# A change to a kernel

A Trainium2 kernel in raw Bass. Each change is traced through the code before it is run; then its result is given, and at the end why.

## The inputs

From the reference program:

~~~python
D_MODEL = 1024
BATCH = 1
SEQ = 1024
DEPTH = 1
D_MIX = D_MODEL
MLA_HEADS = 8
QK_NOPE = 64
QK_ROPE = 32
V_HEAD = 64
Q_LORA = 256
KV_LORA = 128
ROPE_THETA = 10000.0
Q_BLOCK = 128
SG_HEADS = 8
SG_HEAD_DIM = 64
SG_CHUNK = 128
N_EXPERTS = 32
TOP_K = 4
D_EXPERT = D_MODEL
SWIGLU_LIMIT = 7.0
SWIGLU_ALPHA = 1.702
MOE_BLOCK = 128
D_PLE = 256
EPS = 1e-6
IN_COLS = Q_LORA + KV_LORA + QK_ROPE + 2 * SG_HEADS * SG_HEAD_DIM
MLA_WIDTH = MLA_HEADS * V_HEAD
SG_WIDTH = SG_HEADS * SG_HEAD_DIM
kernel_name = "hymba_mla_sgmlp_moe_sandwich_ple"
_drawn_inputs = setup_inputs
def setup_inputs(seed: int = 0) -> dict:
    key = jax.random.key(seed)
    ks = jax.random.split(key, 32)
    f32 = jnp.float32
    def nrm(k, shape, scale):
        return jax.random.normal(k, shape, f32) * scale
    def gain(k, shape):
        return 1.0 + 0.05 * jax.random.normal(k, shape, f32)
    L = DEPTH
    return {
        "x": nrm(ks[0], (BATCH, SEQ, D_MODEL), 1.0),
        "p": nrm(ks[1], (DEPTH, BATCH, SEQ, D_PLE), 1.0),
        "positions": jnp.broadcast_to(jnp.arange(SEQ, dtype=jnp.int32), (BATCH, SEQ)),
        "attn_pre_g": gain(ks[2], (L, D_MODEL)),
        "w_in": nrm(ks[3], (L, D_MODEL, IN_COLS), D_MODEL ** -0.5),
        "q_norm_g": gain(ks[4], (L, Q_LORA)),
        "w_uq": nrm(ks[5], (L, Q_LORA, MLA_HEADS, QK_NOPE + QK_ROPE), Q_LORA ** -0.5),
        "kv_norm_g": gain(ks[6], (L, KV_LORA)),
        "w_ukv": nrm(ks[7], (L, KV_LORA, MLA_HEADS, QK_NOPE + V_HEAD), KV_LORA ** -0.5),
        "sg_norm_g": gain(ks[8], (L, SG_HEADS, SG_HEAD_DIM)),
        "w_spatial": nrm(ks[9], (L, SG_HEADS, SG_CHUNK, SG_CHUNK), SG_CHUNK ** -0.5),
        "b_spatial": 1.0 + 0.1 * jax.random.normal(ks[10], (L, SG_HEADS, SG_CHUNK), f32),
        "mla_out_g": gain(ks[11], (L, MLA_WIDTH)),
        "sg_out_g": gain(ks[12], (L, SG_WIDTH)),
        "w_out": nrm(ks[13], (L, D_MIX, D_MODEL), D_MIX ** -0.5),
        "attn_post_g": gain(ks[14], (L, D_MODEL)),
        "ffn_pre_g": gain(ks[15], (L, D_MODEL)),
        "w_router": nrm(ks[16], (L, D_MODEL, N_EXPERTS), D_MODEL ** -0.5),
        "b_router": nrm(ks[17], (L, N_EXPERTS), 0.01),
        "w_gate_up": nrm(ks[18], (L, N_EXPERTS, D_MODEL, 2 * D_EXPERT), D_MODEL ** -0.5),
        "b_gate_up": nrm(ks[19], (L, N_EXPERTS, 2 * D_EXPERT), 0.02),
        "w_down": nrm(ks[20], (L, N_EXPERTS, D_EXPERT, D_MODEL), D_EXPERT ** -0.5),
        "b_down": nrm(ks[21], (L, N_EXPERTS, D_MODEL), 0.02),
        "ffn_post_g": gain(ks[22], (L, D_MODEL)),
        "w_ple_gate": nrm(ks[23], (L, D_MODEL, D_MODEL), D_MODEL ** -0.5),
        "b_ple_gate": nrm(ks[24], (L, D_MODEL), 0.02),
        "w_ple_proj": nrm(ks[25], (L, D_PLE, D_MODEL), D_PLE ** -0.5),
        "ple_norm_g": gain(ks[26], (L, D_MODEL)),
    }
def setup_inputs(seed=0):
    import zlib
    import numpy as np
    out = dict(_drawn_inputs(seed))
    spreads = {}
    factors = {'b_gate_up': 4.318, 'b_down': 4.939, 'b_ple_gate': 8.0}
    for name, (base, spread) in spreads.items():
        noise = np.random.default_rng([zlib.crc32(name.encode()), seed]).standard_normal(out[name].shape)
        drawn = base * np.exp(spread * noise) if base else spread * noise
        out[name] = __import__('jax').numpy.asarray(drawn.astype(out[name].dtype))
    for name, factor in factors.items():
        out[name] = (out[name] * factor).astype(out[name].dtype)
    return out
~~~

## The kernel

This version passes the check below. Parts that the changes do not touch are left out, as marked.

~~~python
from contextlib import ExitStack
import numpy as np
import concourse.bass as bass
from concourse import mybir
ALU = mybir.AluOpType
ACT = mybir.ActivationFunctionType
AX = mybir.AxisListType
F32 = mybir.dt.float32
F32R = mybir.dt.float32r
I32 = mybir.dt.int32
U32 = mybir.dt.uint32
P = 128
D = 1024
SEQ = 1024
T = SEQ // P
KD = D // P
H = 8
NOPE, ROPE, VH = 64, 32, 64
HR = ROPE // 2
QK = NOPE + ROPE
QL, KVL = 256, 128
QC = QL // P
A_COLS = QL + KVL + ROPE
SGW = 512
IN_COLS = A_COLS + 2 * SGW
HC = SGW // H
E = 32
TOPK = 4
F = 1024
KF = F // P
DP = 256
KP = DP // P
# ... lines 33 to 38 stand in the diff
PI_A = 6.28125
PI_B = float(TWO_PI - PI_A)
ROUND = 1.5 * 2.0 ** 23
R_MAX = 3.1415925
CT = 320
CH = -(-CT // P)
REGION = -(-SEQ // CT) * CT
MORE = TOPK * SEQ // (CT + 1)
MAX_ITEMS = E + MORE
TAB = MAX_ITEMS + 1
WIDTHS = (128, 136, 144, 160, 176, 200, 256, 320)
EMPTY = 1 << 20
N_UNITS = 12
GU_UNITS = 8
RAW = 6
Y_BANKS = (0, 1, 4)
class Chain:
    def __init__(self, m, eng, own):
# ... lines 57 to 62 left out
class Buffers:
    def __init__(self, nc, ctx):
        def sb(name, shape, dt=F32):
            return ctx.enter_context(nc.sbuf_tensor(name, shape, dt))
        self.sem = lambda name: ctx.enter_context(nc.semaphore(name))
# ... lines 68 to 73 left out
        self.h_rows = nc.dram_tensor("h_rows", [SEQ, D], F32).ap()
        self.choice_list = nc.dram_tensor("choice_list", [E * REGION, 2], I32).ap()
        self.y_choices = nc.dram_tensor("y_choices", [SEQ * TOPK, D], F32).ap()
        self.ps = ctx.enter_context(nc.psum_tensor("ps", [P, 8, 512], F32))
        xa = sb("xa", [P, T * D])
        self.xa = xa
        self.x_sb = xa[:, :].rearrange("p (t d) -> p t d", t=T)
        self.za = xa[:, 0:T * A_COLS].rearrange("p (t c) -> p t c", t=T)
        self.qT = xa[0:QK, :].rearrange("p (h s) -> p h s", h=H)
        self.junk = sb("junk", [P, D])
        self.ident = sb("ident", [P, P])
        self.causal = sb("causal", [P, P])
        self.before = sb("before", [P, P])
        self.ones = sb("ones", [P, P])
        self.gains = sb("gains", [P, 20])
        self.stat = sb("stat", [P, 160])
        self.eps = sb("eps", [P, 1])
# ... lines 91 to 97 left out
        self.b_sp = sb("b_sp", [P, H])
# ... lines 99 to 103 left out
        self.bias_cols = sb("bias_cols", [P, 2 * KF + KD, E])
        self.bias_now = sb("bias_now", [P, 2 * KF + KD])
        self.idx_next = sb("idx_next", [P, CH, 2], I32)
        self.idx_now = sb("idx_now", [P, CH, 2], I32)
        self.mix_s = self.stat[:, 128:128 + 2 * T]
        self.g_x, self.g_q, self.g_kv = self.gains[:, 0:8], self.gains[:, 8:10], self.gains[:, 10:11]
        self.g_mix = self.gains[:, 11:19]
    def open_early(self, nc, ctx):
# ... lines 112 to 116 left out
        self.w_in = ring[:, 0:n_in].rearrange("p (k n) -> p k n", k=KD)
        self.w_uq = ring[:, n_in:n_in + 1536].rearrange("p (k n) -> p k n", k=QC)
        self.w_ukv = ring[:, 13056:14080].rearrange("p (h n) -> p h n", h=H)
# ... lines 120 to 125 left out
        self.w_spT = ring[:, 8192:9216].rearrange("p (h s) -> p h s", h=H)
        self.w_sp = ring[:, 9216:10240].rearrange("p (h s) -> p h s", h=H)
        self.sg_g = ring[:, 18176:18688]
        self.w_out = ring[:, 12288:20480].rearrange("p (k n) -> p k n", k=KD)
        self.o_sb = ring[:, 20480:24576].rearrange("p (t c) -> p t c", t=T)
# ... lines 131 to 141 left out
        self.xT = work[:, 0:8192].rearrange("p (k s) -> p k s", k=KD)
        self.kT = work[0:QK, 0:8192].rearrange("p (h s) -> p h s", h=H)
        self.mixT = work[:, 0:8192].rearrange("p (k s) -> p k s", k=KD)
        self.u_sg = work[:, 8192:12288].rearrange("p (t c) -> p t c", t=T)
        self.v_sg = work[:, 12288:16384].rearrange("p (t c) -> p t c", t=T)
    def bank(self, i, rows=P):
        return self.ps[0:rows, i, :]
def columns(vector, k):
    return vector.rearrange("l (k p) -> p (l k)", k=k)
def on_all(vector):
    return vector.rearrange("l n -> (l n)").partition_broadcast(P)
def rope(v, step, x1, x2, cos, sin, tmp, signal=None):
    step(v.tensor_tensor(tmp[0], x1, cos, ALU.mult))
    step(v.tensor_tensor(tmp[1], x2, sin, ALU.mult))
    step(v.tensor_tensor(tmp[2], x2, cos, ALU.mult))
    step(v.tensor_tensor(tmp[3], x1, sin, ALU.mult))
    step(v.tensor_tensor(x1, tmp[0], tmp[1], ALU.subtract))
    step(v.tensor_tensor(x2, tmp[2], tmp[3], ALU.add), signal)
def input_projection(nc, m, x, positions, attn_pre_g, w_in, q_norm_g, w_uq, kv_norm_g, w_ukv, sg_norm_g, b_spatial,
                     mla_out_g, sg_out_g, b_router, b_gate_up, b_down):
    with ExitStack() as ctx:
        sem = m.sem
# ... lines 164 to 170 stand in the diff
        w_in_dve = sem("w_in_dve")
        biasT_psum = sem("biasT_psum")
        biasT_copied = sem("biasT_copied")
# ... lines 174 to 180 stand in the diff
        sines = sem("sines")
        z_psum = sem("z_psum")
        z_latent = sem("z_latent")
        z_gated = sem("z_gated")
        root_latent = sem("root_latent")
        latent_ready = sem("latent_ready")
        v_root = sem("v_root")
        v_gelu_squares = sem("v_gelu_squares")
        v_squared = sem("v_squared")
        latent_squares = sem("latent_squares")
        latentT_psum = sem("latentT_psum")
        latentT_copied = sem("latentT_copied")
# ... lines 193 to 199 stand in the diff
        v_squares = m.ring[:, 18688:18688 + SGW]
        eps = m.eps[:, :]
        n_bias = 2 * KF + KD
# ... lines 203 to 216 stand in the diff
        @block.gpsimd
        def _(pool):
            g = nc.gpsimd
            step = Chain(m, pool, m.pool_step)
            pool.dma_start(m.g_x, columns(attn_pre_g, KD)).then_inc(small_loaded, 16)
            pool.dma_start(m.posi[:, :], positions.rearrange("b (t p) -> p (b t)", p=P)).then_inc(small_loaded, 16)
            pool.dma_start(m.g_q, columns(q_norm_g, QC)).then_inc(small_loaded, 16)
            pool.dma_start(m.g_kv, columns(kv_norm_g, 1)).then_inc(small_loaded, 16)
            pool.dma_start(m.g_mix[:, 0:4], columns(mla_out_g, 4)).then_inc(small_loaded, 16)
            pool.dma_start(m.g_mix[:, 4:8], columns(sg_out_g, 4)).then_inc(small_loaded, 16)
            pool.dma_start(m.b_sp[:, :], b_spatial.rearrange("l h t -> t (l h)")).then_inc(small_loaded, 16)
            pool.dma_start(m.b_r[:, :], on_all(b_router)).then_inc(small_loaded, 16)
            step(g.memset(m.eps[:, :], EPS))
            step(g.memset(m.ident[:, :], 0.0))
            step(g.affine_select(out=m.ident[:, :], in_=m.ident[:, :], compare_op=ALU.not_equal, fill=1.0, base=0,
                                 pattern=[[-1, P]], channel_multiplier=1), consts_ready)
            inv = (np.float32(1.0) / np.power(np.float32(THETA), np.arange(0, ROPE, 2, dtype=np.float32)
                                              / np.float32(ROPE))).astype(np.float32)
            for i in range(HR):
                step(g.memset(m.invf[:, i:i + 1], float(inv[i])), consts_ready)
            step(g.memset(m.causal[:, :], 0.0))
            step(g.affine_select(out=m.causal[:, :], in_=m.causal[:, :], compare_op=ALU.is_ge, fill=NEG, base=0,
                                 pattern=[[-1, P]], channel_multiplier=1))
            step(g.memset(m.ones[:, :], 1.0))
            step(g.affine_select(out=m.before[:, :], in_=m.ones[:, :], compare_op=ALU.is_gt, fill=0.0, base=0,
                                 pattern=[[1, P]], channel_multiplier=-1))
            step(g.iota(m.choice_ids[:, :, :, 0], pattern=[[P, T], [0, TOPK]], base=0, channel_multiplier=1))
            step(g.iota(m.choice_ids[:, :, :, 1], pattern=[[P * TOPK, T], [1, TOPK]], base=0,
                        channel_multiplier=TOPK))
            step(g.memset(m.idx_next[:, :, :], EMPTY))
            pool.wait_ge(small_loaded, 8 * 16)
            pool.wait_ge(w_mid_loaded, 3 * 16)
            for k in range(QC):
                step(g.tensor_scalar(m.w_uq[:, k, :], m.w_uq[:, k, :], m.g_q[:, k:k + 1], None, ALU.mult))
            step(g.tensor_scalar(m.w_ukv, m.w_ukv, m.g_kv, None, ALU.mult))
        @block.scalar
# ... lines 253 to 275 stand in the diff
                step(s.activation(m.u_sg[:, t, :], m.bank(b + 1), ACT.Gelu_apprx_tanh, scale=ms[:, t:t + 1]), z_gated)
                if t >= 1:
                    act.wait_ge(v_squared, t)
                step(s.activation(v_squares, m.v_sg[:, t, :], ACT.Square), v_gelu_squares)
                act.wait_ge(latent_squares, t + 1)
                step(s.activation(lat[:, t, 0:1], lat[:, t, 0:1], ACT.Sqrt, scale=1.0 / QL, bias=eps))
                step(s.activation(lat[:, t, 1:2], lat[:, t, 1:2], ACT.Sqrt, scale=1.0 / KVL, bias=eps), root_latent)
                act.wait_ge(v_squared, t + 1)
                step(s.activation(sgs[:, t, :], sgs[:, t, :], ACT.Sqrt, scale=1.0 / HC, bias=eps), v_root)
        @block.vector
# ... lines 286 to 298 stand in the diff
            r0, r1 = m.rtmp[0][:, :, :], m.rtmp[1][:, :, :]
            wide = [P, T, HR]
            step(v.tensor_tensor(r0, m.posf[:, :].unsqueeze(2).broadcast_to(wide),
                                 m.invf[:, :].unsqueeze(1).broadcast_to(wide), ALU.mult))
            step(v.tensor_scalar(r1, r0, float(1.0 / TWO_PI), ROUND, ALU.mult, ALU.add))
            step(v.tensor_scalar(r1, r1, ROUND, None, ALU.subtract))
# ... lines 305 to 330 stand in the diff
                for a, b, c in ((0, QL, 0), (QL, QL + KVL, 1)):
                    step(v.tensor_tensor_reduce(out=m.small_row[:, 0:b - a], in0=m.za[:, t, a:b], in1=m.za[:, t, a:b],
                                                scale=1.0, scalar=0.0, op0=ALU.mult, op1=ALU.add,
                                                accum_out=lat[:, t, c:c + 1]), latent_squares if c else None)
                rope(v, step, m.za[:, t, QL + KVL:QL + KVL + HR], m.za[:, t, QL + KVL + HR:A_COLS], m.cosb[:, t, :],
                     m.sinb[:, t, :], [r[:, t, :] for r in m.rtmp])
                dve.wait_ge(v_gelu_squares, t + 1)
                step(v.tensor_reduce(out=sgs[:, t, :], in_=v_squares.rearrange("p (h c) -> p h c", h=H), op=ALU.add,
                                     axis=AX.X), v_squared)
                dve.wait_ge(root_latent, t + 1)
                step(v.reciprocal(lat[:, t, :], lat[:, t, :]))
                step(v.tensor_scalar(m.za[:, t, 0:QL], m.za[:, t, 0:QL], lat[:, t, 0:1], None, ALU.mult))
                step(v.tensor_scalar(m.za[:, t, QL:QL + KVL], m.za[:, t, QL:QL + KVL], lat[:, t, 1:2], None,
                                     ALU.mult), latent_ready)
                dve.wait_ge(v_root, t + 1)
                step(v.reciprocal(sgs[:, t, :], sgs[:, t, :]))
                grouped = m.v_sg[:, t, :].rearrange("p (h c) -> p h c", h=H)
                step(v.tensor_tensor(grouped, grouped, sgs[:, t, :].unsqueeze(2).broadcast_to([P, H, HC]), ALU.mult))
                step(v.tensor_tensor(m.v_sg[:, t, :], m.v_sg[:, t, :], m.sg_g, ALU.mult))
                if t >= 1:
                    latentT_copy(t - 1)
            latentT_copy(T - 1)
        @block.tensor
        def _(pe):
            mm, tr = nc.tensor.matmul, nc.tensor.transpose
            pe.wait_ge(consts_ready, 1)
            def transpose_biases(i):
                pe.wait_ge(biases_loaded, 32)
                for c in range(16 * i, min(16 * i + 16, n_bias)):
# ... lines 360 to 385 stand in the diff
            for t in range(T):
# ... lines 387 to 396 stand in the diff
                                  m.w_in[:, k, a:b], start=(k == 0), stop=(k == KD - 1))
                last.then_inc(z_psum, 1)
            transpose_latents(T - 1)
def attention_operands(nc, m, w_spatial):
    with ExitStack() as ctx:
        sem = m.sem
        w_sp_loaded = sem("w_sp_loaded")
        w_spT_psum = sem("w_spT_psum")
        w_spT_copied = sem("w_spT_copied")
        w_spT_masked = sem("w_spT_masked")
        q_psum = sem("q_psum")
        q_copied = sem("q_copied")
        q_roped = sem("q_roped")
        qT_psum = sem("qT_psum")
        qT_act = sem("qT_act")
        qT_dve = sem("qT_dve")
        kv_psum = sem("kv_psum")
        kv_act = sem("kv_act")
# ... lines 415 to 418 left out
        q_row = m.ring[:, 20480:20480 + 2 * H * QK].rearrange("p (b h c) -> p b h c", b=2, h=H)
        half = H // 2
        kv_jobs = [("k", h, s) for h in range(H) for s in range(2)] + [("v", t, 0) for t in range(T)]
# ... lines 422 to 425 left out
        def _(pool):
            g = nc.gpsimd
            step = Chain(m, pool, m.pool_step)
            for h in range(H):
# ... lines 430 to 464 left out
        def _(dve):
            v = nc.vector
            step = Chain(m, dve, m.dve_step)
            for t in range(T + 1):
                if t < T:
                    dve.wait_ge(q_copied, 2 * (t + 1))
                    q = q_row[:, t % 2, :, :]
                    turn = [P, H, HR]
# ... lines 473 to 475 left out
                if t >= 1:
                    dve.wait_ge(qT_psum, t)
                    step(v.tensor_copy(m.qT[:, half:H, (t - 1) * P:t * P], m.bank(5, QK).rearrange(
# ... lines 479 to 486 left out
            for h in range(H):
# ... lines 488 to 492 left out
        def _(pe):
            mm, tr = nc.tensor.matmul, nc.tensor.transpose
            pe.wait_ge(w_sp_loaded, 16)
            for i in range(2):
                for h in range(4):
                    last = tr(m.bank(6 + i)[:, h * P:(h + 1) * P], m.w_sp[:, 4 * i + h, :], m.ident[:, :])
                last.then_inc(w_spT_psum, 1)
            for t in range(T + 1):
# ... lines 501 to 509 left out
                if t >= 1:
# ... lines 511 to 514 left out
                    for h in range(H):
                        last = tr(m.bank(4 + h // half, QK)[:, (h % half) * P:(h % half + 1) * P],
# ... lines 517 to 528 left out
                last.then_inc(kv_psum, 1)
            pe.wait_ge(w_spT_masked, 2)
            for h in range(H):
                if h >= 4:
                    pe.wait_ge(sg_gated, h - 3)
                mm(m.bank(h % 4), m.w_spT[:, h, :], m.v_sg[:, :, h * HC:(h + 1) * HC], start=True,
                   stop=True).then_inc(sg_psum, 1)
def attention(nc, m, w_out, w_out_loaded, w_out_scaled):
    with ExitStack() as ctx:
        sem = m.sem
        empty_ready = sem("empty_ready")
        cleared = sem("cleared")
        scores_psum = sem("scores_psum")
        max_ready = sem("max_ready")
        probs_ready = sem("probs_ready")
        pT_psum = sem("pT_psum")
        pT_act = sem("pT_act")
        pT_dve = sem("pT_dve")
# ... lines 547 to 553 stand in the diff
        nmax, rsum, rinv = m.stat[:, 96:100], m.stat[:, 100:104], m.stat[:, 104:108]
        def wide(n):
            return sum(i >= 4 for _, i in jobs[:n])
        @block.sync
        def _(sp):
            wo = w_out.rearrange("l (k p) n -> p (l k) n", p=P)
            for k in range(0, KD, 4):
                sp.dma_start(m.w_out[:, k:k + 4, :], wo[:, k:k + 4, :]).then_inc(w_out_loaded, 16)
            sp.wait_ge(empty_ready, 1)
            sp.dma_start(m.choice_list.rearrange("(p c) o -> p (c o)", p=P), empty).then_inc(cleared, 16)
            sp.wait_ge(cleared, 16)
        @block.gpsimd
        def _(pool):
            g = nc.gpsimd
            step = Chain(m, pool, m.pool_step)
            step(g.memset(empty, EMPTY), empty_ready)
            pool.wait_ge(w_out_loaded, 32)
            for k in range(KD):
# ... lines 572 to 574 left out
        def _(act):
            s = nc.scalar
            step = Chain(m, act, m.act_step)
            def mix_square(row, c):
                step(s.activation(squares, row, ACT.Square, accum_out=m.mix_s[:, c:c + 1]), m.mix_squares)
            for n in range(N + 1):
                if n < N:
                    w = (jobs[n][1] + 1) * P
                    act.wait_ge(max_ready, n + 1)
                    if n >= 2:
                        act.wait_ge(pT_psum, n - 1)
                    if n >= 4:
                        act.wait_ge(o_ready, n - 3)
                    step(s.activation(m.probs[:, n % 2, 0:w], m.ps[:, 2 * (n % 2):2 * (n % 2) + 2, :].rearrange(
                        "p b c -> p (b c)")[:, 0:w], ACT.Exp, bias=nmax[:, n % 4:n % 4 + 1], scale=SCALE,
                        accum_out=rsum[:, n % 4:n % 4 + 1]), probs_ready)
                if n >= 1:
                    l = n - 1
                    w = min(4, jobs[l][1] + 1) * P
                    act.wait_ge(pT_psum, l + 1)
                    if l >= 2:
                        act.wait_ge(o_psum, l - 1)
                    step(s.activation(m.probsT[:, l % 2, 0:w], m.bank(4)[:, 0:w], ACT.Copy), pT_act)
                if n % T == T // 2:
# ... lines 599 to 607 stand in the diff
            step = Chain(m, dve, m.dve_step)
            for n in range(N + 2):
                if n < N:
                    i = jobs[n][1]
                    w = (i + 1) * P
                    s = m.ps[:, 2 * (n % 2):2 * (n % 2) + 2, :].rearrange("p b c -> p (b c)")
                    dve.wait_ge(scores_psum, n + 1)
                    if n >= 4:
                        dve.wait_ge(probs_ready, n - 3)
                    step(v.tensor_tensor(s[:, w - P:w], s[:, w - P:w], m.causal[:, :], ALU.add))
                    step(v.reduce_max(nmax[:, n % 4:n % 4 + 1], s[:, 0:w], AX.X))
                    step(v.tensor_scalar(nmax[:, n % 4:n % 4 + 1], nmax[:, n % 4:n % 4 + 1], -SCALE, None, ALU.mult),
                         max_ready)
                l = n - 1
                if 0 <= l < N and jobs[l][1] >= 4:
                    w = (jobs[l][1] - 3) * P
                    dve.wait_ge(pT_psum, l + 1)
                    if l >= 2:
# ... lines 626 to 628 left out
                if l >= 0:
                    h, i = jobs[l]
                    dve.wait_ge(probs_ready, l + 1)
                    step(v.reciprocal(rinv[:, l % 4:l % 4 + 1], rsum[:, l % 4:l % 4 + 1]))
                    dve.wait_ge(o_psum, l + 1)
                    step(v.tensor_scalar(m.o_sb[:, i, h * VH:(h + 1) * VH], m.bank(6 + l % 2)[:, 0:VH],
                                         rinv[:, l % 4:l % 4 + 1], None, ALU.mult), o_ready)
        @block.tensor
        def _(pe):
            mm, tr = nc.tensor.matmul, nc.tensor.transpose
            for n in range(-1, N + 1):
                if n + 1 < N:
                    l = n + 1
                    h, i = jobs[l]
# ... lines 643 to 649 left out
                if 0 <= n < N:
                    i = jobs[n][1]
# ... lines 652 to 656 left out
                    for j in range(i + 1):
                        last = tr(m.bank(4 + j // 4)[:, (j % 4) * P:(j % 4 + 1) * P],
                                  m.probs[:, n % 2, j * P:(j + 1) * P], m.ident[:, :])
                    last.then_inc(pT_psum, 1)
                if n >= 1:
                    l = n - 1
                    h, i = jobs[l]
# ... lines 664 to 672 left out
def output_and_router(nc, m, x, w_out_scaled, attn_post_g, ffn_pre_g, w_router):
    with ExitStack() as ctx:
        sem = m.sem
# ... lines 676 to 704 left out
        eps = m.eps[:, :]
        ys, xs = m.stat[:, 16:20], m.stat[:, 20:24]
# ... lines 707 to 729 left out
        def _(sp):
# ... lines 731 to 734 left out
            for t in range(T):
                sp.dma_start(m.x_sb[:, t, :], x_t[:, t, :]).then_inc(m.x_loaded[t], 16)
# ... lines 737 to 756 left out
        def _(act):
            s = nc.scalar
            step = Chain(m, act, m.act_step)
            step(s.activation(mix_s, mix_s, ACT.Sqrt, scale=1.0 / SGW, bias=eps), mix_root)
# ... lines 761 to 766 left out
            for t in range(T):
                act.wait_ge(y_psum, t + 1)
                b = 2 + 2 * (t % 2)
                step(s.activation(m.junk[:, :], m.ps[:, b:b + 2, :].rearrange("p b c -> p (b c)"), ACT.Square,
                                  accum_out=ys[:, 0:1]))
                step(s.activation(ys[:, 1:2], ys[:, 0:1], ACT.Sqrt, scale=1.0 / D, bias=eps), y_root)
                act.wait_ge(x1_ready, t + 1)
                step(s.activation(m.junk[:, :], m.x_sb[:, t, :], ACT.Square, accum_out=xs[:, 0:1]))
                step(s.activation(xs[:, 1:2], xs[:, 0:1], ACT.Sqrt, scale=1.0 / D, bias=eps), x1_root)
# ... lines 776 to 784 left out
        def _(dve):
# ... lines 786 to 788 left out
            step(v.reciprocal(mix_s, mix_s))
            def mix_norm(t):
                step(v.tensor_scalar(m.o_sb[:, t, :], m.o_sb[:, t, :], mix_s[:, t:t + 1], None, ALU.mult))
# ... lines 792 to 804 left out
            for t in range(T):
                b = 2 + 2 * (t % 2)
                dve.wait_ge(y_root, t + 1)
                step(v.reciprocal(ys[:, 2:3], ys[:, 1:2]))
# ... lines 809 to 812 left out
                step(v.tensor_tensor(m.x_sb[:, t, :], m.x_sb[:, t, :], y, ALU.add), x1_ready)
                dve.wait_ge(x1_root, t + 1)
                step(v.reciprocal(xs[:, 2:3], xs[:, 1:2]))
                if t >= 2:
                    dve.wait_ge(h_stored[t % 2], 16 * (t // 2))
                step(v.scalar_tensor_tensor(m.h_row[:, t % 2, :], m.x_sb[:, t, :], xs[:, 2:3], m.ffn_g, ALU.mult,
# ... lines 819 to 843 left out
            step(v.reciprocal(gate_sum, gate_sum))
# ... lines 845 to 883 left out
        def _(pe):
            mm, tr = nc.tensor.matmul, nc.tensor.transpose
            def transpose_mix(t):
# ... lines 887 to 890 left out
                for k in range(KD):
                    src = m.o_sb if k < 4 else m.u_sg
                    last = tr(m.bank(k // 4)[:, (k % 4) * P:(k % 4 + 1) * P],
                              src[:, t, (k % 4) * P:(k % 4 + 1) * P], m.ident[:, :])
                last.then_inc(mixT_psum, 1)
            def transpose_h(t):
# ... lines 897 to 902 left out
                for k in range(KD):
                    last = tr(m.bank(6 + k // 4)[:, (k % 4) * P:(k % 4 + 1) * P],
# ... lines 905 to 956 left out
def experts(nc, m, late, w_gate_up, w_down, p, w_ple_gate, w_ple_proj):
    with ExitStack() as ctx:
        sem = m.sem
        def sb(name, shape, dt=F32):
            return ctx.enter_context(nc.sbuf_tensor(name, shape, dt))
        unit_loaded = [sem(f"unit_loaded{r}") for r in range(RAW)]
# ... lines 963 to 965 left out
        rows_gathered = sem("rows_gathered")
# ... lines 967 to 983 left out
        raw = [sb(f"raw{r}", [P, KD, 256]) for r in range(RAW)]
        rows = sb("rows", [P, CH, D])
# ... lines 986 to 990 left out
        yT = sb("yT", [P, 3, CT])
        y_out = sb("y_out", [P, CH, D])
        block = ctx.enter_context(nc.Block())
        def class_of(eng, i):
            return eng.value_load(m.items[0:1, bass.ds(i + TAB, 1)], min_val=0, max_val=len(WIDTHS))
        def unit_used(eng, i, u):
            if u >= GU_UNITS:
                eng.wait_ge(down_psum, i * KD + 2 * (u - GU_UNITS) + 3)
            else:
                eng.wait_ge(gate_psum if u % 2 == 0 else up_psum, i * KF + u - u % 2 + 2)
        @block.sync
        def _(sp):
            def load_unit(u, expert):
                if u < GU_UNITS:
                    src = w_gate_up.rearrange("l e (k p) n -> (l e) p k n", p=P)
                    c = (u // 2) * 256 + (u % 2) * F
                else:
                    src = w_down.rearrange("l e (k p) n -> (l e) p k n", p=P)
# ... lines 1009 to 1017 stand in the diff
                after = sp.value_load(m.items[0:1, bass.ds(i + 1, 1)], min_val=0, max_val=E - 1)
                for u in range(RAW, N_UNITS + RAW):
                    unit_used(sp, i, u - RAW)
                    load_unit(u % N_UNITS, this if u < N_UNITS else after)
            with sp.Fori(0, KD) as i:
                load_item(i)
                sp.dma_start(late.w_gate[:, bass.ds(i, 1), :], w_ple_gate.rearrange(
# ... lines 1025 to 1034 stand in the diff
            sp.sem_inc(m.mark, 1)
        @block.gpsimd
        def _(pool):
            def load_index(item):
                whole = CT // P
                first = pool.value_load(m.items[0:1, bass.ds(item + 2 * TAB, 1)], min_val=0, max_val=E * REGION - CT)
                pool.dma_start(m.idx_next[:, 0:whole, :], m.choice_list[bass.ds(first, whole * P), :].rearrange(
                    "(c p) o -> p c o", p=P)).then_inc(index_loaded, 16)
                pool.dma_start(m.idx_next[0:CT - whole * P, whole, :],
                               m.choice_list[bass.ds(first + whole * P, CT - whole * P), :]
                               ).then_inc(index_loaded, 16)
            def gather():
                for c in range(CH):
                    pool.indirect_dma_start(rows[:, c, :], None, m.h_rows,
                                            bass.IndirectOffsetOnAxis(m.idx_next[:, c, 0:1], 0),
                                            bounds_check=SEQ - 1, oob_is_err=False).then_inc(rows_gathered, 16)
            pool.wait_ge(m.list_written, 16 * T * TOPK)
            load_index(0)
            pool.wait_ge(cleared, 1)
# ... lines 1054 to 1056 left out
            with pool.Fori(0, MAX_ITEMS) as i:
                with pool.If(class_of(pool, i) > 0):
                    pool.wait_ge(rows_gathered, i * (16 * CH) + 16 * CH)
# ... lines 1060 to 1069 left out
                    for c in range(CH):
# ... lines 1071 to 1073 left out
                    pool.wait_ge(y_stored, i * (16 * CH) + 16 * CH)
                    pool.sem_inc(y_free, 1)
        @block.scalar
        def _(act):
# ... lines 1078 to 1094 left out
            with act.Fori(0, MAX_ITEMS) as i:
                cls = class_of(act, i)
                with act.If(cls > 0):
                    for n in by_width(act, cls):
                        for pair in range(KF // 2):
# ... lines 1100 to 1102 left out
                            s.activation(sig[:, :, 0:n], gate[:, :, 0:n], ACT.Sigmoid,
                                         scale=ALPHA).then_inc(sigmoid_ready, 1)
# ... lines 1105 to 1110 left out
        def _(dve):
# ... lines 1112 to 1122 left out
            with dve.Fori(0, MAX_ITEMS) as i:
                cls = class_of(dve, i)
                with dve.If(cls > 0):
                    for n in by_width(dve, cls):
                        expert = dve.value_load(m.items[0:1, bass.ds(i, 1)], min_val=0, max_val=E - 1)
                        dve.wait_ge(down_read, i * KD + 2)
                        v.tensor_copy(m.bias_now[:, :], m.bias_cols[:, :, bass.ds(expert, 1)].rearrange(
# ... lines 1130 to 1157 left out
        def _(pe):
            tr = nc.tensor.transpose
            def product(bank, u, c, x, ks, n):
                for k in ks:
                    last = nc.tensor.matmul(bank[:, 0:n], raw[u % RAW][:, k, c * P:(c + 1) * P], x[:, k, 0:n],
                                            start=(k == 0), stop=(k == KD - 1))
                return last
            def unit_here(i, u):
                pe.wait_ge(unit_loaded[u % RAW], i * (16 * N_UNITS // RAW) + 16 * (u // RAW + 1))
            def transpose_rows(k):
                for c in range(CH):
                    r = min(P, CT - c * P)
                    last = tr(m.bank(2 + k % 2)[:, c * P:c * P + r], rows[0:r, c, k * P:(k + 1) * P],
                              m.ident[0:r, 0:r])
                last.then_inc(rowsT_psum, 1)
            def transpose_out(i, e, n):
# ... lines 1174 to 1176 left out
                for c in range(-(-n // P)):
                    r = min(P, n - c * P)
                    last = tr(m.bank(Y_BANKS[c], r)[:, (e % 4) * P:(e % 4 + 1) * P], yT[:, e % 3, c * P:c * P + r],
# ... lines 1180 to 1182 left out
            pe.wait_ge(rows_gathered, 16 * CH)
# ... lines 1184 to 1189 left out
            with pe.Fori(0, MAX_ITEMS) as i:
                cls = pe.snap(class_reg)
                with pe.If(cls > 0):
                    for n in by_width(pe, cls):
# ... lines 1194 to 1214 left out
                        pe.wait_ge(rows_gathered, i * (16 * CH) + 32 * CH)
# ... lines 1216 to 1231 left out
class LateWeights:
    def __init__(self, nc, ctx, m):
        both = ctx.enter_context(nc.sbuf_tensor("late_weights", [P, KD * D + KP * D + T * DP], F32))
        self.loaded = m.sem("late_loaded")
        self.w_gate = both[:, 0:KD * D].rearrange("p (k n) -> p k n", k=KD)
        self.w_proj = both[:, KD * D:(KD + KP) * D].rearrange("p (k n) -> p k n", k=KP)
        self.p_sb = both[:, (KD + KP) * D:].rearrange("p (t d) -> p t d", t=T)
def combine_and_embed(nc, m, late, ffn_post_g, b_ple_gate, ple_norm_g, out):
    with ExitStack() as ctx:
        sem = m.sem
        def sb(name, shape):
            return ctx.enter_context(nc.sbuf_tensor(name, shape, F32))
# ... lines 1244 to 1264 left out
        post_g, gate_b, norm_g = (sb(n, [P, D]) for n in ("post_g_row", "gate_b_row", "norm_g_row"))
        inT = sb("inT", [P, 2, KD, P])
        pT = sb("pT", [P, 2, KP, P])
        y_acc = sb("y_acc", [P, 2, D])
        gate_row = sb("gate_row", [P, D])
        choices = sb("choices", [P, 2, TOPK, D])
        prod = sb("prod", [P, T, D])
        block = ctx.enter_context(nc.Block())
        eps = m.eps[:, :]
        ys, gs = m.stat[:, 0:T], m.stat[:, T:2 * T]
# ... lines 1275 to 1277 left out
        def _(sp):
# ... lines 1279 to 1289 left out
            for t in range(T):
                sp.wait_ge(out_ready, t + 1)
                sp.dma_start(out_t[:, t, :], m.x_sb[:, t, :]).then_inc(out_stored, 16)
            sp.wait_ge(out_stored, 16 * T)
        @block.gpsimd
        def _(pool):
            g = nc.gpsimd
            step = Chain(m, pool, m.pool_step)
            for t in range(T):
                pool.wait_ge(embedding_ready, t + 1)
                step(g.tensor_tensor(m.x_sb[:, t, :], m.x_sb[:, t, :], prod[:, t, :], ALU.add), out_ready)
        @block.scalar
        def _(act):
            s = nc.scalar
            step = Chain(m, act, m.act_step)
            def first_choice(t):
# ... lines 1306 to 1308 left out
                step(s.activation(y_acc[:, t % 2, :], choices[:, t % 2, 0, :], ACT.Copy,
                                  scale=m.gates[:, t, 0:1]), first_ready)
            def y_rms(t):
                act.wait_ge(y_ready, t + 1)
                step(s.activation(m.junk[:, :], y_acc[:, t % 2, :], ACT.Square, accum_out=ys[:, t:t + 1]))
                step(s.activation(ys[:, t:t + 1], ys[:, t:t + 1], ACT.Sqrt, scale=1.0 / D, bias=eps), y_root)
# ... lines 1315 to 1334 left out
            for t in range(T):
# ... lines 1336 to 1344 left out
                step(s.activation(m.junk[:, :], prod[:, t, :], ACT.Square, accum_out=gs[:, t:t + 1]))
                step(s.activation(gs[:, t:t + 1], gs[:, t:t + 1], ACT.Sqrt, scale=1.0 / D, bias=eps), gated_root)
        @block.vector
        def _(dve):
            v = nc.vector
            step = Chain(m, dve, m.dve_step)
            def combine(t):
# ... lines 1352 to 1357 left out
                step(v.reciprocal(ys[:, t:t + 1], ys[:, t:t + 1]))
                step(v.scalar_tensor_tensor(y, y, ys[:, t:t + 1], post_g[:, :], ALU.mult, ALU.mult))
                step(v.tensor_tensor(m.x_sb[:, t, :], m.x_sb[:, t, :], y, ALU.add), x2_ready)
# ... lines 1361 to 1363 left out
            def finish(t):
                g = gs[:, t:t + 1]
                dve.wait_ge(gated_root, t + 1)
                step(v.reciprocal(g, g))
# ... lines 1368 to 1385 left out
        def _(pe):
            mm, tr = nc.tensor.matmul, nc.tensor.transpose
            def transpose_p(t):
                for k in range(KP):
                    last = tr(m.bank(6 + t % 2)[:, k * P:(k + 1) * P], late.p_sb[:, t, k * P:(k + 1) * P],
                              m.ident[:, :])
                last.then_inc(pT_psum, 1)
            def transpose_x(t):
                pe.wait_ge(x2_ready, t + 1)
                if t >= 1:
                    pe.wait_ge(inT_act, t)
                    pe.wait_ge(inT_dve, t)
                for k in range(KD):
                    last = tr(m.bank(4 + k // 4)[:, (k % 4) * P:(k % 4 + 1) * P], m.x_sb[:, t, k * P:(k + 1) * P],
                              m.ident[:, :])
                last.then_inc(inT_psum, 1)
            pe.wait_ge(late.loaded, 16 * (2 * KD + 1))
            transpose_p(0)
            for t in range(T):
# ... lines 1405 to 1411 left out
                for j in range(2):
                    for k in range(KP):
                        last = mm(m.bank(2 * (t % 2) + j), pT[:, t % 2, k, :], late.w_proj[:, k, j * 512:(j + 1) * 512],
# ... lines 1415 to 1417 left out
            for t in range(T):
# ... lines 1419 to 1424 left out
                for j in range(2):
                    for k in range(KD):
                        if j == 1 and k == KD - 2 and t + 1 < T:
                            transpose_x(t + 1)
                        last = mm(m.bank(2 * (t % 2) + j), inT[:, t % 2, k, :], late.w_gate[:, k, j * 512:(j + 1) * 512],
                                  start=(k == 0), stop=(k == KD - 1))
                last.then_inc(gate_psum, 1)
def decoder_layer(nc, x, p, positions, attn_pre_g, w_in, q_norm_g, w_uq, kv_norm_g, w_ukv, sg_norm_g, w_spatial,
                  b_spatial, mla_out_g, sg_out_g, w_out, attn_post_g, ffn_pre_g, w_router, b_router, w_gate_up,
                  b_gate_up, w_down, b_down, ffn_post_g, w_ple_gate, b_ple_gate, w_ple_proj, ple_norm_g, out):
    with ExitStack() as ctx:
        ctx.enter_context(nc.allow_non_contiguous_dma(reason="vectors of 1024 elements as columns"))
        m = Buffers(nc, ctx)
        with ExitStack() as early:
            m.open_early(nc, early)
            input_projection(nc, m, x, positions, attn_pre_g, w_in, q_norm_g, w_uq, kv_norm_g, w_ukv, sg_norm_g,
# ... lines 1441 to 1445 left out
        late = LateWeights(nc, ctx, m)
        experts(nc, m, late, w_gate_up, w_down, p, w_ple_gate, w_ple_proj)
        combine_and_embed(nc, m, late, ffn_post_g, b_ple_gate, ple_norm_g, out)
_INS = ["x", "p", "positions", "attn_pre_g", "w_in", "q_norm_g", "w_uq", "kv_norm_g", "w_ukv", "sg_norm_g",
        "w_spatial", "b_spatial", "mla_out_g", "sg_out_g", "w_out", "attn_post_g", "ffn_pre_g", "w_router",
        "b_router", "w_gate_up", "b_gate_up", "w_down", "b_down", "ffn_post_g", "w_ple_gate", "b_ple_gate",
        "w_ple_proj", "ple_norm_g"]
def kernel(**inputs):
# ... lines 1454 to 1461 left out
    out = nc.dram_tensor("out", (1, SEQ, D), F32, kind="ExternalOutput").ap()
# ... lines 1463 to 1465 left out
~~~

## The check

Each version is built for the chip and then run in the instruction-level simulator with its race detector on. The run must end, and the outputs must be finite and agree with the reference within bounds. A version can fail by a data race, a semaphore race, a deadlock, NaN or inf, wrong values, a read of memory that it has not written, or a refusal by the build. The simulator fills memory that was never written with NaN and refuses most reads of bytes that still belong to an earlier tile. The race detector takes semaphore waits and drains, with what follows from them, as order. Queue order serves between TensorE's matmuls and transposes, except in the row-tile case below; on another engine it does not order a compute instruction's write after an earlier compute instruction's read, whatever the distance. It also counts as data races, when nothing orders them, two engines on one PSUM bank and 32-partition quadrant, reads included; two matmuls from different row tiles of one tiling mode into one bank and quadrant; and two Pool instructions in which different Q7 cores both read or both write the same 16 partitions, the cores being counted from each operand's start partition. A wait on an engine's compute instruction covers its earlier compute instructions. Most reads of SBUF or PSUM bytes last written under another tensor's name are refused, padding included.

## Change 1, to the kernel above

~~~diff
--- before.py
+++ after.py
@@ -33,6 +33,7 @@
 EPS = 1e-6
 SCALE = float(QK) ** -0.5
 LIMIT, ALPHA = 7.0, 1.702
+TILE_ORDER = (0, 2, 4, 6, 7, 5, 3, 1)
 THETA = 10000.0
 NEG = -3.0e38
 TWO_PI = 2 * np.pi
@@ -164,7 +165,7 @@
         x_loaded = m.x_loaded
         biases_loaded = sem("biases_loaded")
         small_loaded = sem("small_loaded")
-        w_in_loaded = sem("w_in_loaded")
+        w_in_loaded = [sem(f"w_in_loaded{k}") for k in range(KD // 2)]
         w_mid_loaded = sem("w_mid_loaded")
         consts_ready = sem("consts_ready")
         w_in_act = sem("w_in_act")
@@ -174,7 +175,6 @@
         xT_psum = sem("xT_psum")
         xT_act = sem("xT_act")
         xT_dve = sem("xT_dve")
-        squares_x = sem("squares_x")
         root_x = sem("root_x")
         rstd_x = sem("rstd_x")
         angles = sem("angles")
@@ -193,7 +193,6 @@
         block = ctx.enter_context(nc.Block())
         bgu_rows = m.work[0:E, 8192:8192 + 2 * F]
         bd_rows = m.work[0:E, 8192 + 2 * F:8192 + 2 * F + D]
-        ssx = m.stat[:, 0:T]
         ms = m.stat[:, T:2 * T]
         lat = m.stat[:, 2 * T:4 * T].rearrange("p (t c) -> p t c", t=T)
         sgs = m.stat[:, 32:32 + T * H].rearrange("p (t h) -> p t h", t=T)
@@ -203,14 +202,14 @@
         @block.sync
         def _(sp):
             x_t = x.rearrange("b (t p) d -> p (b t) d", p=P)
+            wi = w_in.rearrange("l (k p) n -> p (l k) n", p=P)
             for t in range(T):
                 sp.dma_start(m.x_sb[:, t, :], x_t[:, t, :]).then_inc(x_loaded[t], 16)
                 if t == 1:
                     sp.dma_start(bgu_rows, b_gate_up.rearrange("l e n -> (l e) n")).then_inc(biases_loaded, 16)
                     sp.dma_start(bd_rows, b_down.rearrange("l e n -> (l e) n")).then_inc(biases_loaded, 16)
-            wi = w_in.rearrange("l (k p) n -> p (l k) n", p=P)
-            for k in range(0, KD, 2):
-                sp.dma_start(m.w_in[:, k:k + 2, :], wi[:, k:k + 2, :]).then_inc(w_in_loaded, 16)
+                    for k in range(0, KD, 2):
+                        sp.dma_start(m.w_in[:, k:k + 2, :], wi[:, k:k + 2, :]).then_inc(w_in_loaded[k // 2], 16)
             sp.dma_start(m.sg_g, on_all(sg_norm_g.rearrange("l h c -> l (h c)"))).then_inc(w_mid_loaded, 16)
             sp.dma_start(m.w_uq, w_uq.rearrange("l (k p) h c -> p (l k) (h c)", p=P)).then_inc(w_mid_loaded, 16)
             sp.dma_start(m.w_ukv, w_ukv.rearrange("l p h c -> (l p) h c")).then_inc(w_mid_loaded, 16)
@@ -253,23 +252,27 @@
         def _(act):
             s = nc.scalar
             step = Chain(m, act, m.act_step)
-            for t in range(T):
+            def prepare_x(t):
                 act.wait_ge(x_loaded[t], 16)
-                step(s.activation(m.junk[:, :], m.x_sb[:, t, :], ACT.Square, accum_out=ssx[:, t:t + 1]), squares_x)
+                step(s.activation(m.junk[:, :], m.x_sb[:, t, :], ACT.Square, accum_out=ms[:, t:t + 1]))
+                step(s.activation(ms[:, t:t + 1], ms[:, t:t + 1], ACT.Sqrt, scale=1.0 / D, bias=eps), root_x)
                 act.wait_ge(xT_psum, t + 1)
-                step(s.activation(m.xT[:, 0:4, t * P:(t + 1) * P], m.bank(2 * (t % 2)).rearrange(
+                step(s.activation(m.xT[:, 0:4, t * P:(t + 1) * P], m.bank(6).rearrange(
                     "p (k s) -> p k s", k=4), ACT.Copy), xT_act)
+            act.wait_ge(consts_ready, 1)
+            prepare_x(0)
             act.wait_ge(small_loaded, 8 * 16)
-            act.wait_ge(w_in_loaded, 4 * 16)
             for k in range(1, KD, 2):
+                act.wait_ge(w_in_loaded[k // 2], 16)
                 step(s.activation(m.w_in[:, k, :], m.w_in[:, k, :], ACT.Copy, scale=m.g_x[:, k:k + 1]), w_in_act)
-            step(s.activation(ms, ssx, ACT.Sqrt, scale=1.0 / D, bias=eps), root_x)
             act.wait_ge(angles, 1)
             step(s.activation(m.sinb[:, :, :], m.rtmp[0][:, :, :], ACT.Sin))
             step(s.activation(m.cosb[:, :, :], m.rtmp[0][:, :, :], ACT.Sin, scale=0.5), sines)
-            act.wait_ge(rstd_x, 1)
             act.wait_ge(biasT_psum, 2)
             for t in range(T):
+                if t + 1 < T:
+                    prepare_x(t + 1)
+                act.wait_ge(rstd_x, t + 1)
                 act.wait_ge(z_psum, t + 1)
                 b = 3 * (t % 2)
                 step(s.activation(m.v_sg[:, t, :], m.bank(b + 2), ACT.Gelu_apprx_tanh, scale=ms[:, t:t + 1]), z_gated)
@@ -286,13 +289,21 @@
         def _(dve):
             v = nc.vector
             step = Chain(m, dve, m.dve_step)
-            for t in range(T):
+            def prepare_x(t):
+                dve.wait_ge(root_x, t + 1)
+                step(v.reciprocal(ms[:, t:t + 1], ms[:, t:t + 1]), rstd_x)
                 dve.wait_ge(xT_psum, t + 1)
-                step(v.tensor_copy(m.xT[:, 4:8, t * P:(t + 1) * P], m.bank(2 * (t % 2) + 1).rearrange(
+                step(v.tensor_copy(m.xT[:, 4:8, t * P:(t + 1) * P], m.bank(7).rearrange(
                     "p (k s) -> p k s", k=4)), xT_dve)
+            prepare_x(0)
+            for i in range(2):
+                dve.wait_ge(biasT_psum, i + 1)
+                n = min(16, n_bias - 16 * i)
+                step(v.tensor_copy(m.bias_cols[:, 16 * i:16 * i + n, :], m.bank(6 + i)[:, 0:n * E].rearrange(
+                    "p (c e) -> p c e", e=E)), biasT_copied)
             dve.wait_ge(small_loaded, 8 * 16)
-            dve.wait_ge(w_in_loaded, 4 * 16)
             for k in range(0, KD, 2):
+                dve.wait_ge(w_in_loaded[k // 2], 16)
                 step(v.tensor_scalar(m.w_in[:, k, :], m.w_in[:, k, :], m.g_x[:, k:k + 1], None, ALU.mult), w_in_dve)
             dve.wait_ge(consts_ready, 1 + HR)
             step(v.tensor_copy(m.posf[:, :], m.posi[:, :]))
@@ -305,26 +316,20 @@
             step(v.scalar_tensor_tensor(r0, r1, -PI_A, r0, ALU.mult, ALU.add))
             step(v.scalar_tensor_tensor(r0, r1, -PI_B, r0, ALU.mult, ALU.add))
             step(v.tensor_scalar(r0, r0, R_MAX, -R_MAX, ALU.min, ALU.max), angles)
-            dve.wait_ge(root_x, 1)
-            step(v.reciprocal(ms, ms), rstd_x)
-            for i in range(2):
-                dve.wait_ge(biasT_psum, i + 1)
-                n = min(16, n_bias - 16 * i)
-                step(v.tensor_copy(m.bias_cols[:, 16 * i:16 * i + n, :], m.bank(6 + i)[:, 0:n * E].rearrange(
-                    "p (c e) -> p c e", e=E)), biasT_copied)
             dve.wait_ge(sines, 1)
             step(v.tensor_tensor(m.cosb[:, :, :], m.cosb[:, :, :], m.cosb[:, :, :], ALU.mult))
             step(v.tensor_scalar(m.cosb[:, :, :], m.cosb[:, :, :], -2.0, 1.0, ALU.mult, ALU.add))
-            dve.wait_ge(rstd_x, 1)
             dve.wait_ge(w_mid_loaded, 3 * 16)
             def latentT_copy(t):
                 dve.wait_ge(latentT_psum, t + 1)
                 tok = slice(t * P, (t + 1) * P)
-                b = m.bank(6 + t % 2)
+                b = m.bank(6)
                 step(v.tensor_copy(m.cqT[:, :, tok], b[:, 0:QL].rearrange("p (k s) -> p k s", k=QC)))
                 step(v.tensor_copy(m.ckvT[:, tok], b[:, QL:QL + P]))
                 step(v.tensor_copy(m.krT[NOPE:QK, tok], b[NOPE:QK, QL + P:QL + 2 * P]), latentT_copied)
             for t in range(T):
+                if t + 1 < T:
+                    prepare_x(t + 1)
                 dve.wait_ge(z_psum, t + 1)
                 step(v.tensor_scalar(m.za[:, t, :], m.bank(3 * (t % 2))[:, 0:A_COLS], ms[:, t:t + 1], None, ALU.mult),
                      z_latent)
@@ -360,26 +365,25 @@
                     last = tr(m.bank(6 + i)[:, (c - 16 * i) * E:(c - 16 * i + 1) * E],
                               m.work[0:E, 8192 + c * P:8192 + (c + 1) * P], m.ident[0:E, 0:E])
                 last.then_inc(biasT_psum, 1)
-            for t in range(T):
+            def transpose_x(t):
                 pe.wait_ge(x_loaded[t], 16)
-                if t >= 2:
-                    pe.wait_ge(xT_act, t - 1)
-                    pe.wait_ge(xT_dve, t - 1)
+                if t == 1:
+                    pe.wait_ge(biasT_copied, 2)
+                if t >= 3:
+                    pe.wait_ge(latentT_copied, t - 2)
                 for k in range(KD):
-                    last = tr(m.bank(2 * (t % 2) + k // 4)[:, (k % 4) * P:(k % 4 + 1) * P],
+                    last = tr(m.bank(6 + k // 4)[:, (k % 4) * P:(k % 4 + 1) * P],
                               m.x_sb[:, t, k * P:(k + 1) * P], m.ident[:, :])
                 last.then_inc(xT_psum, 1)
+            transpose_x(0)
+            pe.wait_ge(xT_act, 1)
+            pe.wait_ge(xT_dve, 1)
             for i in range(2):
                 transpose_biases(i)
-            pe.wait_ge(xT_act, T)
-            pe.wait_ge(xT_dve, T)
             def transpose_latents(t):
                 pe.wait_ge(latent_ready, t + 1)
-                if t < 2:
-                    pe.wait_ge(biasT_copied, t + 1)
-                else:
-                    pe.wait_ge(latentT_copied, t - 1)
-                b = m.bank(6 + t % 2)
+                pe.wait_ge(xT_act, min(t + 2, T))
+                b = m.bank(6)
                 for i in range(3):
                     tr(b[:, i * P:(i + 1) * P], m.za[:, t, i * P:(i + 1) * P], m.ident[:, :])
                 tr(b[0:QK, 3 * P:4 * P], m.za[:, t, A_COLS - QK:A_COLS], m.ident[:, :]).then_inc(latentT_psum, 1)
@@ -387,10 +391,14 @@
                 if t >= 2:
                     pe.wait_ge(z_latent, t - 1)
                     pe.wait_ge(z_gated, 2 * (t - 1))
+                pe.wait_ge(xT_act, t + 1)
+                pe.wait_ge(xT_dve, t + 1)
                 for k in range(KD):
                     if t == 0:
                         pe.wait_ge(w_in_act if k % 2 else w_in_dve, k // 2 + 1)
-                    if t >= 1 and k == KD - 2:
+                    if k == KD // 2 and t + 1 < T:
+                        transpose_x(t + 1)
+                    if t >= 1 and k == KD - 1:
                         transpose_latents(t - 1)
                     for j, (a, b) in enumerate(((0, A_COLS), (A_COLS, A_COLS + SGW), (A_COLS + SGW, IN_COLS))):
                         last = mm(m.bank(3 * (t % 2) + j)[:, 0:b - a], m.xT[:, k, t * P:(t + 1) * P],
@@ -547,7 +555,7 @@
         o_psum = sem("o_psum")
         o_ready = sem("o_ready")
         block = ctx.enter_context(nc.Block())
-        jobs = [(h, i) for h in range(H) for i in range(T)]
+        jobs = [(h, i) for h in range(H) for i in TILE_ORDER]
         N = len(jobs)
         empty = m.junk[:, 0:E * REGION * 2 // P].bitcast(I32)
         squares = m.scr[:, 2560:3072]
@@ -599,9 +607,9 @@
                     mix_square(m.u_sg[:, n // T, :], T + n // T)
                 if n - 2 >= N - T:
                     act.wait_ge(o_ready, n - 1)
-                    mix_square(m.o_sb[:, (n - 2) % T, :], (n - 2) % T)
+                    mix_square(m.o_sb[:, jobs[n - 2][1], :], jobs[n - 2][1])
             act.wait_ge(o_ready, N)
-            mix_square(m.o_sb[:, T - 1, :], T - 1)
+            mix_square(m.o_sb[:, jobs[N - 1][1], :], jobs[N - 1][1])
         @block.vector
         def _(dve):
             v = nc.vector
@@ -1009,9 +1017,8 @@
                     c = (u - GU_UNITS) * 256
                 src = src[bass.ds(expert, 1), :, :, c:c + 256].rearrange("e p k n -> (e p) k n")
                 sp.dma_start(raw[u % RAW][:, :, :], src).then_inc(unit_loaded[u % RAW], 16)
+            sp.wait_ge(rows_gathered, 16 * CH)
             for u in range(RAW):
-                if u == RAW // 2:
-                    sp.wait_ge(rows_gathered, 16 * CH)
                 load_unit(u, 0)
             def load_item(i):
                 this = sp.value_load(m.items[0:1, bass.ds(i, 1)], min_val=0, max_val=E - 1)
@@ -1025,10 +1032,10 @@
                     "l (k p) n -> p (l k) n", p=P)[:, bass.ds(i, 1), :]).then_inc(late.loaded, 16)
                 sp.dma_start(late.p_sb[:, bass.ds(i, 1), :], p.rearrange(
                     "l b (t p) d -> p (l b t) d", p=P)[:, bass.ds(i, 1), :]).then_inc(late.loaded, 16)
+            sp.dma_start(late.w_proj, w_ple_proj.rearrange("l (k p) n -> p (l k) n", p=P)).then_inc(late.loaded, 16)
             with sp.Fori(KD, MAX_ITEMS) as i:
                 with sp.If(class_of(sp, i) > 0):
                     load_item(i)
-            sp.dma_start(late.w_proj, w_ple_proj.rearrange("l (k p) n -> p (l k) n", p=P)).then_inc(late.loaded, 16)
             n_items = sp.value_load(m.items[0:1, 3 * TAB:3 * TAB + 1], min_val=E, max_val=MAX_ITEMS)
             for r in range(RAW):
                 sp.wait_ge(unit_loaded[r], n_items * (16 * N_UNITS // RAW) + 16)
~~~

### Trace

1. The hunks in diff order.
 - `TILE_ORDER` is added.
 - `w_in_loaded` becomes four semaphores. `squares_x` and `ssx` go.
 - The sync queue issues the `w_in` loads after x tile 1.
 - ACT: `prepare_x(t)` squares into `ms`, roots it (`root_x`) and copies bank 6 into `xT[:, 0:4]` (`xT_act`). It is called for tile 0 and then for tile t+1 at the head of trip t.
 - DVE: `prepare_x(t)` takes the reciprocal (`rstd_x`) and copies bank 7 (`xT_dve`). The bias copies move up, and latents are copied from bank 6 only.
 - PE: `transpose_x(t)` goes to banks 6 and 7, inside the product loop at k = 4. `transpose_latents(t-1)` goes to bank 6 at k = 7, with new waits.
 - Attention: `jobs` follow `TILE_ORDER`, and the o_sb squares index by job.
 - Experts: the `rows_gathered` wait comes before all unit loads, and the `w_proj` DMA moves ahead of the second loop.

2. `w_in_loaded`: for k = 0, 2, 4, 6 the pair goes to `w_in_loaded[k // 2]` with one DMA of 16 each. ACT at k = 1, 3, 5, 7 and DVE at k = 0, 2, 4, 6 each wait for 16 on index k // 2, which is 0 to 3. One DMA per semaphore means that 16 says everything landed, as the Trainium skill's DMA page requires. `wi` is now defined before its use inside the t loop. This one closes.

3. `ms`: does any read come before its write? ACT writes the sum and the root into `ms[:, t]` with `root_x` = t+1. DVE waits `root_x, t + 1` and rewrites it with `rstd_x` = t+1. ACT waits `rstd_x, t + 1` before using it as the Gelu scale, and DVE uses it after its own step. `eps` is read after ACT's `consts_ready, 1`; the eps memset is an earlier chained Pool step. Ordered.

4. `za` overlays `x_sb`, and x tiles are now read late. With A_COLS = 416, `za[:, t]` covers columns 416t to 416t+415.
 - t = 0 lies in x tile 0. t = 2 covers 832 to 1247, in x tiles 0 and 1. t = 7 ends at 3327, in x tile 3. The highest x tile touched never exceeds t.
 - DVE writes `za[:, t]` after `z_psum, t + 1`. PE issued that product after `transpose_x(t)` and after `pe.wait_ge(xT_act, t + 1)`, which follows ACT's Square of tile t. All readers of the overlaid tiles are therefore ordered ahead of the write.

5. Banks 6 and 7 at the start. `transpose_x(0)` writes both. PE waits `xT_act, 1` and `xT_dve, 1`, then writes the biases (16 blocks in bank 6, 8 in bank 7). Trip 0, k = 4: `transpose_x(1)` waits `biasT_copied, 2`. DVE copies both banks after `prepare_x(0)` and before its w_in scaling, so neither order nor progress is lost here.

6. Progress of the loop. ACT trip t needs `xT_psum` = t+2, which PE gives in trip t at k = 4. For t+1 >= 3 that needs `latentT_copied` = t-1, given by DVE at the end of its trip t-1, which needs latents t-2 from PE trip t-1. At t = 2: `transpose_x(3)` needs `latentT_copied` = 1, from DVE trip 1, which needs `z_psum` = 2, already raised. No cycle shows.

7. Bank 6 within a trip: can `transpose_latents` overwrite x tiles that ACT has not copied yet? In PE trip t, the line `if k == KD // 2 and t + 1 < T: transpose_x(t + 1)` comes before `if t >= 1 and k == KD - 1: transpose_latents(t - 1)`. By hand, trip 1:
 - Top of trip: waits `xT_act, 2` and `xT_dve, 2` (tile 1 copied).
 - k = 4: `transpose_x(2)`; no semaphore wait beyond `x_loaded[2]`. Bank 6 now holds the first half of tile 2 transposed, and `xT_psum` = 3.
 - k = 7: `transpose_latents(0)` waits `latent_ready, 1` and `xT_act, min(0 + 2, 8)` = 2, then writes all 512 columns of bank 6.
 - ACT's reader of that data is `prepare_x(2)`, which waits `xT_psum, 3`, copies `m.bank(6)` and raises `xT_act` to 3.
 The wait for 2 was met at the top of the same trip, so it adds nothing. Covering the copy of tile 2 needs 3.

8. Does `latent_ready, 1` cover that copy? DVE raises it in its trip 0 after `root_latent, 1`. ACT raises `root_latent` in its trip 0, ahead of `v_root`, while `prepare_x(2)` opens ACT trip 1. So `latent_ready` covers ACT only up to `root_latent` of trip 0, where `xT_act` is 2. `z_latent` and `z_gated` are waited on only from trip 2, for trips older still. DVE's copy is from bank 7 and says nothing of ACT. Nothing orders the ACT read of bank 6 before the PE write.

9. How likely is the overlap? After `root_latent`, DVE runs a reciprocal and two short scalings before `latent_ready`. ACT still has to run a Sqrt, then the [128, 1024] Square, another Sqrt and the copy. The overwrite probably comes before or during that copy, so tile 2's first four blocks would be latents. The Trainium skill's PSUM page says hardware does not arbitrate a TensorE write against a ScalarE read of one bank and quadrant; software must order them.

10. Other trips. Trip 2: `transpose_x(3)`, then `transpose_latents(1)` waiting for 3 where 4 is needed. Trip 6: `transpose_x(7)`, then `transpose_latents(5)` waiting for 7 where 8 is needed. Trip 7 has no `transpose_x`, and min(8, 8) = 8 suffices; the final call needs 8 as well. The shortfall repeats in trips 1 to 6.

11. The reverse direction: `transpose_x(t)` after the latents in bank 6 waits `latentT_copied, t - 2`. For tile 3 that is 1, the copy of latents 0, the last latents written there. That side is sound.

12. Attention. `jobs[n - 2][1]` for n-2 from 56 to 62, plus job 63, runs over the last head's tiles 0, 2, 4, 6, 7, 5, 3 and 1, each once. `wide(n)` counts from `jobs`, so it follows the new order. Its uses stand in left-out lines. The `mix_square` column matches the row.

13. Experts. The `w_proj` DMA adds the same 16 to `late.loaded`, total 16 * 17, and its destination is unchanged. The earlier `rows_gathered, 16 * CH` wait only delays unit loads; the printed Pool lines before the gather wait on `list_written` and `cleared`, whose producers are partly in left-out lines.

14. Weighing: steps 2 to 6 and 11 to 13 give no failure in the printed lines. Steps 7 to 10 give an unordered TensorE write against a ScalarE read of bank 6, in six trips on every schedule, since no semaphore chain connects them. Wrong values would follow, but the race detector should meet the conflict first. The forecast is a data race on PSUM bank 6.

Verdict before the run: it fails with a data race (chance of passing: 3 in 100).

### Result

The version failed with a data race.

~~~text
PsumBankConflict: PSUM bank conflict (core 0): Activation READ(ps) and the earlier PE WRITE(ps) both use PSUM bank 6, partitions 0-31, and nothing orders them: the earlier instruction is PE instruction #94 and engine Activation is only synchronized with PE instructions through #84.
Prior Instruction I-916 :  PE Matmult wait:S[xT_act]>=2 out=[dt.float32@ps_set+3072:[[4096, 128], [1, 128]]] in=[dt.float32@ident_set:[[128, 128], [1, 128]], dt.float32@xa_set:[[8192, 128], [1, 128]]] start_tensor_calc=True stop_tensor_calc=True is_transpose=True tile_size=(128, 128) tile_position=(0, 0) 
Current Instruction I-203 : ACT Activation wait:S[xT_psum]>=3 out=[dt.float32@work_set+256:[[16384, 128], [1024, 4], [1, 128]]] in=[dt.float32@ps_set+3072:[[4096, 128], [1, 512]], 0, 1, 0] func=ActivationFunctionType.Copy  update:S[xT_act]++1
~~~

## Trying a fix

Steps 7, 8 and 10 found this: I-203, waiting `S[xT_psum]>=3`, is the copy of tile 2, and I-916, waiting `S[xT_act]>=2`, opens `transpose_latents(0)`. The wait must reach `t + 3`. Step 11's side also has a gap: without `transpose_x` nothing holds latents 6 and 7 behind the copies of latents 5 and 6.

~~~diff
--- before.py
+++ after.py
@@ -383,5 +383,7 @@
             def transpose_latents(t):
                 pe.wait_ge(latent_ready, t + 1)
-                pe.wait_ge(xT_act, min(t + 2, T))
+                pe.wait_ge(xT_act, min(t + 3, T))
+                if t >= 1:
+                    pe.wait_ge(latentT_copied, t)
                 b = m.bank(6)
                 for i in range(3):
~~~

`transpose_latents(t)` runs after `transpose_x(t + 2)`, whose ACT copy makes `xT_act` t + 3; the cap serves the last two calls. Waiting `latentT_copied, t` orders the previous latent copy first, also in trip 7 and after the loop. ACT reaches that copy once its previous trip ends, and DVE's copy needs only latents already issued, so no cycle appears. The remaining risk is another hidden fault in attention or experts, partly in left-out lines. Chance of passing: 88 in 100.

The patched version passed the check.

The run confirms that the patched order passes the check; no chip ran it. The second gap is not on step 11's own side, which holds as written (x transposes after latents): it lies between one latent fill and the next. The patch cures both gaps in `transpose_latents`, though no run tested the `latentT_copied` wait alone and no message named the second gap. That wait is redundant in trips 2 to 6, where `transpose_x` already holds the same count. What is given up is the overlap of the latent transposes with ACT's copy of the next x tile. The printed lines show no other place to mend.

## Why change 1 failed

Columns of a bank may be refilled only after the reader of their last fill, so the writer has to wait for that reader's count or for something ordered after it. `transpose_latents(t)` waited for `xT_act` t + 2, and ACT raises t + 3 only after copying the tile in bank 6. `latent_ready` is not ordered after that copy. The skill's PSUM page says that hardware raises a collision and does not arbitrate; a late copy would also read latents, so a chip is harmed (not run).

Before the change, x transposes used banks 0 to 3, PE waited `xT_act, T` before the first latents, and the latents alternated between banks 6 and 7 with their own `latentT_copied` wait in every call from tile 2 on.

The trace in hindsight. The forecast was right, by the reported cause. Steps 7 and 8 decided it. The shortfall in trips 1 to 6 recounts correctly.

Step 10's "min(8, 8) = 8 suffices" is false for bank 6 as a whole: it covers ACT's copy only. `transpose_latents(6)` also needs `latentT_copied` 6 and the final call 7, and `latent_ready` comes before those copies in DVE's trips. Step 14's claim that steps 2 to 6 and 11 to 13 give no failure leaves this gap unseen; the patched version closes it.

Step 9's "first four blocks would be latents" is overstated: the fourth is overwritten on 96 of 128 partitions.

The result settles step 9's guess of an early overwrite for this run. Steps 12 and 13 lean partly on left-out lines.

To carry over. When several fills in a software pipeline share one PSUM bank, number them in issue order and check that every next fill is ordered after the read of the last fill of the same columns, by a wait on that reader's count or on something that follows it, and that it is ordered, one way or the other, against another engine's reads of other columns of that bank and quadrant, the last trips included, where a skipped fill takes its waits away.
